# A change to a kernel

A Trainium2 kernel in raw Bass. Each change is traced through the code before it is run; then its result is given, and at the end why.

## The inputs

From the reference program:

~~~python
D_MODEL = 1024
BATCH = 1
SEQ = 512
DEPTH = 2
DEC_BATCH = 8
DEC_SEQ = 4
PAST_LEN = 4096
PAGE_SIZE = 128
D_MIX = D_MODEL
GROUP_WIDTH = D_MIX // 4
HEAD_DIM = 64
CONV_WIDTH = 4
EPS = 1e-6
SSD_WIDTH = GROUP_WIDTH
SSD_HEADS = SSD_WIDTH // HEAD_DIM
SSD_STATE = 64
SSD_GROUPS = 2
SSD_CONV_DIM = SSD_WIDTH + 2 * SSD_GROUPS * SSD_STATE
SSD_CHUNK = 64
RET_WIDTH = GROUP_WIDTH
RET_HEADS = RET_WIDTH // HEAD_DIM
RET_CHUNK = 64
ROPE_BASE = 10000.0
GLA_WIDTH = GROUP_WIDTH
GLA_HEADS = 4
GLA_KEY_WIDTH = GLA_WIDTH // 2
GLA_DK = GLA_KEY_WIDTH // GLA_HEADS
GLA_DV = GLA_WIDTH // GLA_HEADS
GLA_GATE_RANK = 16
GLA_GATE_TEMP = 16.0
GLA_CHUNK = 16
LRU_WIDTH = GROUP_WIDTH
LRU_BLOCKS = LRU_WIDTH // HEAD_DIM
LRU_BLOCK_DIM = HEAD_DIM
LRU_C = 8.0
D_FF = -(-8 * D_MODEL // (3 * 256)) * 256
IN_DIM = sum(IN_WIDTHS)
kernel_name = 'hybrid_parallel_heads_decode_step'
~~~

The reference program's inputs, by name, type and shape:

~~~text
x_prompt: float32 [1, 512, 1024]
x_sample: float32 [8, 4, 1024]
state_ssd_conv: float32 [2, 8, 3, 512]
state_ssd: float32 [2, 8, 4, 64, 64]
state_ret: float32 [2, 8, 4, 64, 64]
state_gla: float32 [2, 8, 4, 32, 64]
state_lru_conv: float32 [2, 8, 3, 256]
state_lru: float32 [2, 8, 256]
norm_mix: float32 [2, 1024]
w_in: float32 [2, 1024, 3092]
ssd_conv_w: float32 [2, 4, 512]
ssd_conv_b: float32 [2, 512]
ssd_dt_bias: float32 [2, 4]
ssd_a_log: float32 [2, 4]
ssd_d: float32 [2, 4]
ssd_norm: float32 [2, 256]
ret_norm: float32 [2, 256]
gla_w_gate2: float32 [2, 16, 128]
gla_b_gate: float32 [2, 128]
gla_norm: float32 [2, 256]
lru_conv_w: float32 [2, 4, 256]
lru_conv_b: float32 [2, 256]
lru_w_a: float32 [2, 4, 64, 64]
lru_b_a: float32 [2, 256]
lru_w_x: float32 [2, 4, 64, 64]
lru_b_x: float32 [2, 256]
lru_lambda: float32 [2, 256]
w_out: float32 [2, 1024, 1024]
norm_ffn: float32 [2, 1024]
w_gate: float32 [2, 1024, 2816]
w_up: float32 [2, 1024, 2816]
w_down: float32 [2, 2816, 1024]
norm_final: float32 [1024]
~~~

## The kernel

This version passes the check below. Parts that the changes do not touch are left out, as marked.

~~~python
from contextlib import ExitStack
import numpy as np
import concourse.bass as bass
from concourse import mybir
ALU = mybir.AluOpType
ACT = mybir.ActivationFunctionType
AX_X = mybir.AxisListType.X
F32 = mybir.dt.float32
F32R = mybir.dt.float32r
P = 128
DM = 1024
KT = DM // P
# ... lines 13 to 17 left out
TOK = SEQ + NS
# ... lines 19 to 23 left out
CH = [(c, c * P, P) for c in range(SEQ // P)] + [(4, SEQ, NS)]
# ... lines 25 to 29 left out
IN_UNITS = [("misc", None), ("xbc", 256), ("xbc", 384), ("xbc", 512), ("xbc", 640), ("lx", 2836), ("lx", 2964),
# ... lines 31 to 34 left out
NIN = len(IN_UNITS)
OUT0 = NIN
FFN0 = OUT0 + KT
GROUP = KT
GU = 2 * GROUP + KT
NGRP = FT // GROUP
REST = FT - NGRP * GROUP
REST0 = FFN0 + NGRP * GU
NUNIT = REST0 + 2 * REST + KT
RING = 3
LU = -(-NUNIT // 6) * 6
PAD = LU - NUNIT
assert GU % RING == 0 and (FFN0 % RING, REST0 % RING) == (0, 0)
OUT_K = [0, 1, 6, 7, 4, 5, 2, 3]
G_SSD, G_RET, G_GLA, G_LRU = 0, 1, 2, 3
def columns(widths):
    at, out = 0, {}
# ... lines 52 to 55 left out
CONST, NCONST = columns([
    ("keep", P), ("after", P), ("centre", P), ("ones", 1),
# ... lines 58 to 63 left out
PARAM, NPARAM = columns([
    ("norm_ffn", 8), ("norm_next", 8), ("ssd_conv_w", 16), ("ssd_conv_b", 4), ("lru_conv_w", 8),
    ("lru_conv_b", 2), ("ssd_d", 2), ("ssd_norm", 2), ("ret_norm", 2), ("gla_norm", 2), ("gla_b", 1),
# ... lines 67 to 69 left out
def at_slot(s, name, *args):
    SLOTS.setdefault(s, []).append((name, *args))
at_slot(2, "dt")
at_slot(4, "gla_gate")
at_slot(7, "gla_cum")
for _c in range(5):
    _late = int(_c == 4)
    at_slot(12 + 2 * _c, "ssd_a", _c)
    at_slot(13 + 2 * _c + _late, "ssd_b", _c)
    at_slot(25 + 2 * _c, "gla_a", _c)
# ... lines 80 to 102 stand in the diff
        self.sem, self.per_layer, self.start = sem, per_layer, start
    def at(self, layer, n):
        return layer * self.per_layer + (self.start + n)
def trunk(nc, weights, params, consts, x, s_ssd, s_ret, s_gla, y, o_conv, o_ssd, o_ret, o_gla, o_lru,
          n_ssd, n_ret, n_gla):
    with ExitStack() as ctx:
        def sb(name, cols, dt=F32, parts=P):
            return ctx.enter_context(nc.sbuf_tensor(name, [parts, *cols], dt))
        def sem(name):
            return ctx.enter_context(nc.semaphore(name))
        def signal(name, per_layer, start=0):
            return Signal(sem(name), per_layer, start)
        h = sb("h", [KT, TOK])
        xh, xl = sb("xh", [KT, TOK], F32R), sb("xl", [KT, TOK], F32R)
        raw = sb("raw", [RING, KT * P])
        wh, wl = sb("wh", [RING, KT * P], F32R), sb("wl", [RING, KT * P], F32R)
# ... lines 119 to 132 left out
        sq_sum = sb("sq_sum", [TOK])
        PT = sq_sum[:, 0:4 * P].rearrange("p (h i) -> p h i", h=4)
        D = sb("D", [4, P])
        kz = sb("kz", [4, P])
        qt = sb("qt", [2, 2, P])
        E = sb("E", [2, P])
        ge = sb("ge", [3, P])
        V, K, Vd = sb("V", [256]), sb("K", [256]), sb("Vd", [256])
        dS = sb("dS", [256])
        S_ssd, S_gla, S_ret = sb("S_ssd", [256]), sb("S_gla", [256]), sb("S_ret", [256])
        S0 = sb("S0", [1024])
        Vx = sb("Vx", [1024 + 2 * TOK])
        S1 = Vx[:, 0:1024]
        sq = Vx[:, 1024:1024 + 2 * TOK].rearrange("p (t n) -> p t n", t=2)
# ... lines 147 to 169 left out
        dense, M = bank[0:3], bank[3:8]
        def cst(name, parts=P, lo=0, n=None):
            at, w = CONST[name]
            return cs[0:parts, at + lo:at + (w if n is None else lo + n)]
        def exact(name, parts=P, lo=0, n=None):
            at, w = EXACT[name]
            return cx[0:parts, at + lo:at + (w if n is None else lo + n)]
        def par(name, i=0, n=1):
            at, _ = PARAM[name]
            return pr[:, at + i:at + i + n]
        def masks(c, name):
            return cst(name + "_s" if c == SAMPLE else name, CH[c][2])
        gain_loaded, consts_loaded, exact_loaded = sem("gain_loaded"), sem("consts_loaded"), sem("exact_loaded")
        x_loaded = [sem(f"x_loaded{i}") for i in range(KT // 2)]
        raw_loaded = [sem(f"raw_loaded{i}") for i in range(RING)]
        hi_done, lo_done = sem("hi_done"), sem("lo_done")
        dense_done = sem("dense_done")
        dense_free = Signal(sem("dense_free"), 2 * LU, 3)
        params_free = signal("params_free", 1, 1)
        params_loaded = signal("params_loaded", 16)
        s0_loaded = signal("s0_loaded", 48)
        stored = sem("stored")
        STORES = 8 * 16
# ... lines 193 to 199 stand in the diff
        rstd_done = signal("rstd_done", 2, 1)
        rs_spread = signal("rs_spread", 2, 1)
        gate_out = signal("gate_out", FT)
        gate_silu = signal("gate_silu", FT)
        act_out = signal("act_out", FT)
        act_hi = signal("act_hi", FT)
        act_lo = signal("act_lo", FT)
        dt_out, dt_turned, sp_in, sp_exp = (signal(n, 1) for n in ("dt_out", "dt_turned", "sp_in", "sp_exp"))
        dt_ready = signal("dt_ready", 1)
        conv_done = signal("conv_done", 6)
        conv_silu = signal("conv_silu", 4)
        ssd_a, ssd_e, ssd_dx, ssd_bin, ssd_b, ssd_s = (
            signal(n, 5) for n in ("ssd_a", "ssd_e", "ssd_dx", "ssd_bin", "ssd_b", "ssd_s"))
        lru_mm, lru_sig, lru_prod, lru_root, lru_free = (
            signal(n, 2) for n in ("lru_mm", "lru_sig", "lru_prod", "lru_root", "lru_free"))
        gla_gmm, gla_ge = signal("gla_gmm", 1), signal("gla_ge", 1)
        gla_diff, gla_exp, gla_pre, gla_a, gla_bin, gla_b, gla_s, gla_o = (
            signal(n, 5) for n in ("gla_diff", "gla_exp", "gla_pre", "gla_a", "gla_bin", "gla_b", "gla_s", "gla_o"))
        rot_in, rot_out = signal("rot_in", 4), signal("rot_out", 2)
        rot_sent = signal("rot_sent", 2 * 4 * 16)
        ret_a, ret_bin, ret_b, ret_s = (signal(n, 5) for n in ("ret_a", "ret_bin", "ret_b", "ret_s"))
        gate_in = signal("gate_in", 8)
        gate_act = signal("gate_act", 8)
        y_out = signal("y_out", 8)
        y_hi = signal("y_hi", 8)
        y_lo = signal("y_lo", 8)
        n_in = signal("n_in", 1)
        n_sq, n_mm, n_mean, n_root, n_rstd = (
            signal(n, 3) for n in ("n_sq", "n_mm", "n_mean", "n_root", "n_rstd"))
        n_spread = signal("n_spread", 6)
        n_used = signal("n_used", 6)
        cent_mm, cent_out = signal("cent_mm", 1), signal("cent_out", 1)
        exact_done = sem("exact_done")
        y_final, y_stored = sem("y_final"), sem("y_stored")
        def operand(k):
            return gh[k // 2][:, k % 2, :], gl[k // 2][:, k % 2, :]
        def samples(row, first, n=SLEN):
# ... lines 237 to 241 left out
        def _(sp):
# ... lines 243 to 249 left out
            with sp.Fori(0, DEPTH * LU // RING) as turn:
                for s in range(RING):
                    sp.wait_ge(lo_done, turn * RING + (s + 1))
                    sp.dma_start(raw[:, s, :], weights[turn * RING + (s + RING)]).then_inc(raw_loaded[s], 16)
            for s in range(RING):
                sp.wait_ge(raw_loaded[s], 16 * (DEPTH * LU // RING + 1))
# ... lines 256 to 261 left out
        def _(pool):
            def split(s, n):
                pool.wait_ge(hi_done, n + 1)
                nc.gpsimd.tensor_tensor(wl[:, s, :], raw[:, s, :], wh[:, s, :].bitcast(F32),
                                        ALU.subtract).then_inc(lo_done, 1)
            for s in range(RING):
                split(s, s)
            with pool.Fori(0, DEPTH * LU // RING) as turn:
                for s in range(RING):
                    split(s, turn * RING + (s + RING))
        @block.scalar
        def _(act):
            a = nc.scalar.activation
            def hi_first(s):
                act.wait_ge(raw_loaded[s], 16)
                a(wh[:, s, :], raw[:, s, :], ACT.Copy).then_inc(hi_done, 1)
            def hi_ahead(layer, u):
                s = u % RING
                act.wait_ge(raw_loaded[s], layer * (16 * LU // RING) + 16 * (u // RING + 2))
                act.wait_ge(dense_done, layer * (2 * LU) + 2 * (u + 1))
                a(wh[:, s, :], raw[:, s, :], ACT.Copy).then_inc(hi_done, 1)
            def hi_ahead_group(layer, g, i):
                s = i % RING
                act.wait_ge(raw_loaded[s], layer * (16 * LU // RING) + g * (16 * GU // RING)
                            + 16 * ((FFN0 + i) // RING + 2))
                act.wait_ge(dense_done, layer * (2 * LU) + g * (2 * GU) + 2 * (FFN0 + i + 1))
                a(wh[:, s, :], raw[:, s, :], ACT.Copy).then_inc(hi_done, 1)
# ... lines 289 to 295 stand in the diff
                act.wait_ge(mean_done.sem, mean_done.at(layer, i + 1))
                a(rstd[:, 0:5], rstd[:, 0:5], ACT.Sqrt).then_inc(root_done.sem, 1)
            act.dma_start(tz[:, 0, 0:KT], consts[:, NCONST:NCONST + KT]).then_inc(gain_loaded, 16)
            for i in range(KT // 2):
                act.dma_start(h[:, 2 * i:2 * i + 2, :], x[:, 2 * i:2 * i + 2, :]).then_inc(x_loaded[i], 16)
            hi_first(0)
            act.wait_ge(gain_loaded, 16)
            for m in range(KT):
                act.wait_ge(x_loaded[m // 2], 16)
                if m >= 3:
# ... lines 306 to 313 stand in the diff
                act.wait_ge(params_free.sem, params_free.at(layer, 0))
                act.dma_start(pr[:], params[layer]).then_inc(params_loaded.sem, 16)
                act.dma_start(S0[:], s_ssd[layer]).then_inc(s0_loaded.sem, 16)
                def dt(_=None):
# ... lines 318 to 327 left out
                def ssd_a_(c):
                    n = CH[c][2]
                    w = NS + NSEQ if c == SAMPLE else P
                    act.wait_ge(ssd_a.sem, ssd_a.at(layer, c + 1))
# ... lines 332 to 336 left out
                def lru_gates(t):
                    act.wait_ge(lru_mm.sem, lru_mm.at(layer, t + 1))
                    if t:
                        act.wait_ge(lru_free.sem, lru_free.at(layer, t))
                    for b in range(2):
                        a(lru_m[:, b * (CW // 2):(b + 1) * (CW // 2)], M[b][:, 0:CW // 2], ACT.Sigmoid,
                          bias=par("lru_b_a", t))
                    for b in range(2):
                        a(lru_g[:, b * (CW // 2):(b + 1) * (CW // 2)], M[2 + b][:, 0:CW // 2], ACT.Sigmoid,
                          bias=par("lru_b_x", t))
                    act.drain()
                    a(lru_a[:, 0:CW], lru_m[:, 0:CW], ACT.Exp, scale=lru_neg[:, t:t + 1])
                    a(lru_u[:, 0:CW], lru_m[:, 0:CW], ACT.Tanh, scale=lru_pos[:, t:t + 1]).then_inc(lru_sig.sem, 1)
                    act.wait_ge(lru_prod.sem, lru_prod.at(layer, t + 1))
                    a(lru_m[:, 0:CW], lru_m[:, 0:CW], ACT.Sqrt).then_inc(lru_root.sem, 1)
                def gla_gate(_=None):
                    act.wait_ge(gla_gmm.sem, gla_gmm.at(layer, 1))
                    for b in range(2):
                        a(tz[:, 0, b * HALF:(b + 1) * HALF], M[b][:, 0:HALF], ACT.Identity, bias=par("gla_b"))
# ... lines 356 to 361 left out
                def gla_pre_(c):
# ... lines 363 to 370 left out
                    a(ge[:, :, 0:n], ge[:, :, 0:n], ACT.Exp, scale=s).then_inc(gla_exp.sem, 1)
                def gla_b_(c):
                    _, off, n = CH[c]
                    act.wait_ge(gla_b.sem, gla_b.at(layer, c + 1))
                    for t in range(2):
                        src = M[2][:, t * P:t * P + n] if c < SAMPLE else M[2 + t][:, 0:n]
                        ins = a(gv[:, t, off:off + n], src, ACT.Copy)
# ... lines 378 to 382 left out
                def norm_root(i, n):
                    act.wait_ge(n_mean.sem, n_mean.at(layer, i + 1))
                    a(rstd[:, 0:n], rstd[:, 0:n], ACT.Sqrt).then_inc(n_root.sem, 1)
                def squares(src):
                    a(sq, src, ACT.Square).then_inc(n_sq.sem, 1)
# ... lines 388 to 410 stand in the diff
                        to, of = slice(32 * q, 32 * q + 32), slice(32 * (q ^ 1), 32 * (q ^ 1) + 32)
# ... lines 412 to 428 stand in the diff
                            gate(u - GATE0, ACT.Gelu_apprx_tanh if name == "ly" else ACT.Silu)
                    for name, *args in SLOTS.get(s, []):
                        if name in stages:
                            stages[name](*args)
                        if (name, *args) == ("ssd_b", SAMPLE):
# ... lines 434 to 437 left out
                            act.dma_start(S0[:, 0:512], s_gla[layer]).then_inc(s0_loaded.sem, 16)
# ... lines 439 to 441 left out
                        if name == "gla_a" and args[0] < SAMPLE:
                            gla_pre_(args[0] + 1)
                        if (name, *args) == ("gla_b", SAMPLE):
                            act.wait_ge(gla_s.sem, gla_s.at(layer, 5))
                            act.dma_start(o_gla[layer], S_gla[:]).then_inc(stored, 16)
                            act.dma_start(n_gla[layer], S1[:, 0:512]).then_inc(stored, 16)
                            act.dma_start(S0[:], s_ret[layer]).then_inc(s0_loaded.sem, 16)
                        if (name, *args) == ("ret_b", SAMPLE):
# ... lines 450 to 455 stand in the diff
                root(layer, 0)
                def ffn_unit(i, count):
# ... lines 458 to 460 left out
                    else:
                        act.wait_ge(act_out.sem, count)
                        a(operand(i // 2)[0], tz[:, 1, :], ACT.Copy).then_inc(act_hi.sem, 1)
# ... lines 464 to 468 left out
                for i in range(2 * REST + KT):
                    hi_ahead(layer, REST0 + i)
# ... lines 471 to 474 left out
                for i in range(PAD):
                    hi_ahead(layer, NUNIT + i)
# ... lines 477 to 479 left out
        def _(dve):
# ... lines 481 to 499 left out
                dve.drain()
            def xl_tile(layer, i, m, gain):
# ... lines 502 to 508 stand in the diff
            v.memset(rstd[:], 1.0)
            dve.drain().then_inc(params_free.sem, 1)
# ... lines 511 to 516 left out
            with dve.Fori(0, DEPTH) as layer:
                def take(u, half):
                    q = 2 * u + half
                    dve.wait_ge(dense_done, layer * (2 * LU) + (q + 1))
                    return dense[q % 3][:, 0:HALF], slice(half * HALF, (half + 1) * HALF)
                def conv(t, half):
                    u, slot = 1 + t, t % 3
                    acc, cols = take(u, half)
                    row = cbuf[:, slot, :]
                    if half == 0:
# ... lines 527 to 530 left out
                        tt(row[:, 3:3 + HALF], acc, rs_bcast[:, cols], ALU.mult).then_inc(dense_free.sem, 1)
# ... lines 532 to 534 left out
                    tt(samples(row, 3), by_sequence(acc[:, n:HALF]), by_sequence(rs_bcast[:, SEQ:TOK]),
                       ALU.mult).then_inc(dense_free.sem, 1)
# ... lines 537 to 548 left out
                def evacuate(u, half):
# ... lines 550 to 554 left out
                    acc, cols = take(u, half)
                    if name == "misc":
                        ins = tt(misc[:, cols], acc[0:64], rs_bcast[0:64, cols], ALU.mult)
                        ins.then_inc(dense_free.sem, 1)
# ... lines 559 to 561 left out
                    if name == "gq":
                        stt(gqkc[:, 0, cols], acc, GDK ** -0.5, rs_bcast[:, cols], ALU.mult,
                            ALU.mult).then_inc(dense_free.sem, 1)
                        return
                    first = [n for n, _ in IN_UNITS].index(name)
                    dst = {"gk": gqkc[:, 1:2, :], "gv": gv, "rk": rk, "rq": rq, "rv": rv, "z": tz, "rg": ret_gate,
                           "gr": tz, "ly": tz}[name][:, u - first, cols]
                    tt(dst, acc, rs_bcast[:, cols], ALU.mult).then_inc(dense_free.sem, 1)
# ... lines 570 to 617 left out
                def ssd_a_(c):
                    _, off, n = CH[c]
                    dve.wait_ge(ssd_a.sem, ssd_a.at(layer, c + 1))
# ... lines 621 to 623 left out
                    tt(qt[:, c % 2, :, 0:n], E[:, :, 0:n], xbc[:, 3, off:off + n].unsqueeze(1).to_broadcast([P, 2, n]),
# ... lines 625 to 635 left out
                def ssd_b_(c):
                    _, off, n = CH[c]
                    dve.wait_ge(ssd_b.sem, ssd_b.at(layer, c + 1))
                    for g in range(2):
                        xs = xbc[:, g, off:off + n]
                        stt(xs, xs, par("ssd_d", g), M[g][:, 0:n], ALU.mult, ALU.add)
                    if c == SAMPLE:
                        dve.wait_ge(s0_loaded.sem, s0_loaded.at(layer, 16))
                        tt(S1.rearrange("p (r b d) -> p r b d", r=2, b=NSEQ),
                           S0[:].rearrange("p (r b d) -> p r b d", r=2, b=NSEQ),
# ... lines 646 to 649 left out
                    else:
                        tt((S_ssd if c == 0 else dS)[:], M[2][:, 0:256], cst("ssd_blocks"), ALU.mult)
                        if c:
                            dve.drain()
                            for r in range(2):
# ... lines 655 to 661 stand in the diff
                    dve.drain()
                    stt(lru_m[:, 0:CW], lru_m[:, 0:CW], 1.0, lru_u[:, 0:CW], ALU.add, ALU.mult).then_inc(lru_prod.sem, 1)
                    v.memset(lru_a[:, SEQ + 2:STREAM - 1:7], 0.0)
                    dve.wait_ge(lru_root.sem, lru_root.at(layer, t + 1))
                    tt(lru_u[:, 0:CW], lru_m[:, 0:CW], lru_g[:, 0:CW], ALU.mult)
                    dve.drain()
                    copy(lru_u[:, SEQ + 2:STREAM - 1:7], par("lru_h0", 8 * t, 8))
                    dve.drain()
                    v.tensor_tensor_scan(hl[:, t, 0:CW], lru_a[:, 0:CW], lru_u[:, 0:CW], 0.0, ALU.mult, ALU.add)
                    dve.drain()
                    copy(lru_last[:, t, 0:1], hl[:, t, SEQ - 1:SEQ])
                    copy(lru_last[:, t, 1:9].unsqueeze(2), samples(hl[:, t, :], 3, 1)).then_inc(lru_free.sem, 1)
                def gla_cum(_=None):
# ... lines 675 to 677 left out
                    for c, off, n in CH:
                        v.tensor_tensor_scan(gqkc[:, 2, off:off + n], cst("reset_s") if c == SAMPLE else cst("ones").to_broadcast([P, n]),
                                             tz[:, 0, off:off + n], 0.0, ALU.mult, ALU.add)
                    dve.drain()
                def gla_pre_(c):
                    _, off, n = CH[c]
                    q, k, cum = (gqkc[:, i, off:off + n] for i in range(3))
                    if c < SAMPLE:
# ... lines 686 to 688 left out
                        tt(ge[:, 0, :].rearrange("p (j i) -> p j i", j=4), ref.to_broadcast([P, 4, 32]), blocks, ALU.subtract)
                        tt(ge[:, 1, :], cum[:, n - 1:n].to_broadcast([P, n]), cum, ALU.subtract)
                        dve.drain()
                        ts(D[:], D[:], CLAMP, None, ALU.min)
                    else:
                        ts(ge[:, 0, 0:n], cum, -1.0, None, ALU.mult)
                        tt(by_sequence(ge[:, 1, 0:n]), by_sequence(cum)[:, :, SLEN - 1:SLEN].to_broadcast([P, NSEQ, SLEN]),
                           by_sequence(cum), ALU.subtract)
                        dve.drain()
                    ts(ge[:, 0, 0:n], ge[:, 0, 0:n], CLAMP, None, ALU.min)
                    copy(ge[:, 2, 0:n], cum)
                    dve.drain().then_inc(gla_diff.sem, 1)
                    dve.wait_ge(gla_exp.sem, gla_exp.at(layer, c + 1))
                    tt(ge[:, 0, 0:n], ge[:, 0, 0:n], k, ALU.mult)
# ... lines 703 to 709 stand in the diff
                    dve.drain().then_inc(gla_pre.sem, 1)
                def gla_a_(c):
                    _, off, n = CH[c]
# ... lines 713 to 723 left out
                    if c < SAMPLE:
                        gla_pre_(c + 1)
                def gla_b_(c):
                    dve.wait_ge(gla_b.sem, gla_b.at(layer, c + 1))
                    if c == SAMPLE:
                        dve.wait_ge(s0_loaded.sem, s0_loaded.at(layer, 32))
                        s1 = S1[:, 0:512]
                        tt(s1.rearrange("p (b d) -> p b d", b=NSEQ), S0[:, 0:512].rearrange("p (b d) -> p b d", b=NSEQ),
# ... lines 732 to 734 left out
                    else:
                        tt((S_gla if c == 0 else dS)[:], M[3][:, 0:256], cst("gla_blocks"), ALU.mult)
                        if c:
                            dve.drain()
                            stt(S_gla[:], S_gla[:], gla_last[:, c % 2, 0:1], dS[:], ALU.mult, ALU.add)
                    dve.drain().then_inc(gla_s.sem, 1)
                def rotate(i):
                    buf, swapped = (rq, sq) if i else (rk[:], rv[:])
# ... lines 743 to 749 left out
                def ret_a_(c):
                    _, off, n = CH[c]
# ... lines 752 to 766 left out
                def ret_b_(c):
                    _, off, n = CH[c]
                    dve.wait_ge(ret_b.sem, ret_b.at(layer, c + 1))
                    if c == SAMPLE:
                        for e in range(2):
                            rows = slice(64 * e, 64 * e + 64)
                            copy(rv[rows, :, off:off + n], M[3 - e][rows, 0:2 * n].rearrange("p (t i) -> p t i", t=2))
                        dve.wait_ge(s0_loaded.sem, s0_loaded.at(layer, 48))
                        for t in range(2):
                            cols = slice(512 * t, 512 * t + 512)
                            stt(S1[:, cols], S0[:, cols], cst("ret_last_s")[:, t:t + 1], M[t][:], ALU.mult, ALU.add)
                    else:
# ... lines 779 to 782 left out
                        if c:
                            dve.drain()
                            for t in range(2):
                                cols = slice(P * t, P * t + P)
# ... lines 787 to 789 left out
                def z_gate(t):
# ... lines 791 to 806 left out
                def low(i, g, t, src):
                    dve.wait_ge(y_hi.sem, y_hi.at(layer, i + 1))
                    tt(gl[g][:, t, :], src, gh[g][:, t, :].bitcast(F32), ALU.subtract).then_inc(y_lo.sem, 1)
# ... lines 810 to 818 left out
                def ssd_norm_(i):
                    dve.wait_ge(n_spread.sem, n_spread.at(layer, 4 + i))
                    for t in range(2):
                        ins = normed(xbc[:, t, :], sample if i else prompt, par("ssd_norm", t),
# ... lines 823 to 832 left out
                def lru_out(t):
# ... lines 834 to 838 left out
                def centre(_=None):
# ... lines 840 to 844 left out
                def ret_norm_(_=None):
                    dve.wait_ge(n_spread.sem, n_spread.at(layer, 6))
                    for t in range(2):
                        normed(rv[:, t, :], prompt, par("ret_norm", t), M[t][:])
                        ins = normed(rv[:, t, :], sample, par("ret_norm", t), M[2][:, t * NS:(t + 1) * NS])
                    ins.then_inc(n_used.sem, 1)
                    dve.drain()
                def ret_out(t):
                    dve.wait_ge(gate_act.sem, gate_act.at(layer, 7 + t))
# ... lines 854 to 860 stand in the diff
                    "lru_out": lru_out, "centre": centre, "ret_stat": lambda: norm_rstd(2, 4, 64),
                    "ret_norm": ret_norm_,
                }
                for s in range(2 * NIN):
# ... lines 865 to 868 left out
                def add_to_h(u, m):
                    for half in range(2):
                        acc, cols = take(u, half)
                        ins = tt(h[:, m, cols], h[:, m, cols], acc, ALU.add)
                        ins.then_inc(dense_free.sem, 1 + (2 * PAD if (u, half) == (NUNIT - 1, 1) else 0))
# ... lines 874 to 881 left out
                new_h(0, OUT0, "norm_ffn")
                def ffn_pair(j, count, taken):
                    dve.drain()
                    for i in range(4):
                        acc, cols = taken(i)
                        tt(tz[:, i // 2, cols], acc, rs_bcast[:, cols], ALU.mult).then_inc(dense_free.sem, 1)
# ... lines 888 to 893 left out
                    hi, lo = operand(j)
                    tt(lo, tz[:, 1, :], hi.bitcast(F32), ALU.subtract).then_inc(act_lo.sem, 1)
                with dve.Fori(0, NGRP) as g:
                    def take_g(i, half):
                        q = 2 * (FFN0 + i) + half
                        dve.wait_ge(dense_done, layer * (2 * LU) + g * (2 * GU) + (q + 1))
                        return dense[q % 3][:, 0:HALF], slice(half * HALF, (half + 1) * HALF)
                    for j in range(GROUP):
                        ffn_pair(j, layer * FT + g * GROUP + (j + 1), lambda i: take_g(2 * j + i // 2, i % 2))
                    for m in range(KT):
                        for half in range(2):
                            acc, cols = take_g(2 * GROUP + m, half)
                            tt(h[:, m, cols], h[:, m, cols], acc, ALU.add).then_inc(dense_free.sem, 1)
# ... lines 907 to 913 left out
        def _(pe):
            mm = nc.tensor.matmul
            def turn(out, src, n_in=P):
                return mm(out, src, exact("ident", n_in, 0, n_in).bitcast(F32), start=True, stop=True)
            def spread(out, c):
                n = CH[c][2]
                mm(out, rstd_hi[0:n, c:c + 1].to_broadcast([n, P]), exact("ident", n, 0, n), start=True, stop=False)
# ... lines 921 to 933 stand in the diff
                for c, off, n in CH:
# ... lines 935 to 959 stand in the diff
                    pe.wait_ge(dt_out.sem, dt_out.at(layer, 1))
                    for c, off, n in CH:
                        ins = mm(M[4][0:n, 4 * c:4 * c + 4], misc[32:36, off:off + n], cx[32:36, 32:36].bitcast(F32),
                                 start=True, stop=True)
                    ins.then_inc(dt_turned.sem, 1)
                def ssd_a_(c):
                    _, off, n = CH[c]
# ... lines 967 to 974 left out
                    for r in range(2):
                        for g in range(2):
                            mm(M[1][64 * g:64 * g + 64, r * P:r * P + w],
                               log_a[0:n, c, 2 * g + r:2 * g + r + 1].to_broadcast([n, 64]),
                               exact("upper" + s_, n).bitcast(F32), start=True, stop=True)
                    mm(M[1][0:n, 256:260], masks(c, "after"), log_a[0:n, c, :], start=True, stop=True)
                    rows4 = M[0][0:n, :].rearrange("p (h i) -> p h i", h=4)[:, :, 0:n]
                    mm(rows4, exact("ident", n, 0, n), exact("neg" + s_, n).unsqueeze(1).to_broadcast([n, 4, n]),
                       start=True, stop=False, skip_group_check=True)
                    for part in parts:
                        mm(rows4, exact("minus" + s_, n), part[0:n, c, :].unsqueeze(2).to_broadcast([n, 4, n]),
                           start=False, stop=False, skip_group_check=True)
                    for hd in range(4):
                        for part in parts:
                            mm(M[0][0:n, hd * P:hd * P + n], part[0:n, c, hd:hd + 1].to_broadcast([n, n]),
                               exact("upper" + s_, n, 0, n), start=False, stop=part is log_a_lo, skip_group_check=True)
                    for g in range(2):
                        rows = slice(64 * g, 64 * g + 64)
# ... lines 993 to 995 left out
                    ins.then_inc(ssd_a.sem, 1)
                def ssd_b_(c):
                    _, off, n = CH[c]
# ... lines 999 to 1008 left out
                    if c < SAMPLE:
                        mm(M[2][:, 0:256], K[0:n, 0:P], Vd[0:n, :], start=True, stop=True).then_inc(ssd_b.sem, 1)
                        return
                    for r in range(2):
                        for g in range(2):
                            rows = slice(64 * g, 64 * g + 64)
# ... lines 1015 to 1019 left out
                    for hd in range(4):
                        g, r = hd // 2, hd % 2
                        ins = mm(M[2 + r][64 * g:64 * g + 64, :], K[0:n, 64 * g:64 * g + 64],
                                 Vx[0:n, 512 * hd:512 * hd + 512], start=True, stop=True)
                    ins.then_inc(ssd_b.sem, 1)
                def lru_gates(t):
                    if t == 0:
                        pe.wait_ge(conv_done.sem, conv_done.at(layer, 6))
                        pe.wait_ge(ssd_s.sem, ssd_s.at(layer, 5))
                    else:
                        pe.wait_ge(lru_sig.sem, lru_sig.at(layer, 1))
                    w = par("lru_w", 0, 512)
                    for i in range(2):
                        for b in range(2):
                            ins = mm(M[2 * i + b][:, 0:CW // 2], w[:, (2 * i + t) * P:(2 * i + t + 1) * P],
                                     lru_x[:, t, b * (CW // 2):(b + 1) * (CW // 2)], start=True, stop=True)
                    ins.then_inc(lru_mm.sem, 1)
                def gla_gate(_=None):
                    pe.wait_ge(params_loaded.sem, params_loaded.at(layer, 16))
                    for b in range(2):
                        ins = mm(M[b][:, 0:HALF], par("gate2", 0, P)[0:16], misc[0:16, b * HALF:(b + 1) * HALF],
                                 start=True, stop=True)
                    ins.then_inc(gla_gmm.sem, 1)
                def gla_a_(c):
                    _, off, n = CH[c]
                    pe.wait_ge(gla_pre.sem, gla_pre.at(layer, c + 1))
                    if c == 0:
                        pe.wait_ge(lru_sig.sem, lru_sig.at(layer, 2))
                    if c < SAMPLE:
                        for j in range(4):
                            for hd in range(4):
                                mm(M[0][32 * j:32 * j + 32, hd * P:(hd + 1) * P], kz[:, hd, 32 * j:32 * j + 32],
# ... lines 1052 to 1058 stand in the diff
                def gla_b_(c):
                    _, off, n = CH[c]
                    pe.wait_ge(gla_bin.sem, gla_bin.at(layer, c + 1))
# ... lines 1062 to 1066 left out
                    for hd in range(4):
                        t, e = hd // 2, hd % 2
                        out = (M[2 + t] if c == SAMPLE else M[2])[64 * e:64 * e + 64]
                        out = out[:, 0:n] if c == SAMPLE else out[:, t * P:t * P + n]
# ... lines 1071 to 1077 stand in the diff
                        return
                    pe.drain()
                    for hd in (0, 2, 1, 3):
                        t, e = hd // 2, hd % 2
# ... lines 1082 to 1088 stand in the diff
                                 Vx[0:n, 512 * hd:512 * hd + 512], start=True, stop=True, tile_position=(0, 32 * hd))
                    ins.then_inc(gla_b.sem, 1)
                def ret_a_(c):
                    _, off, n = CH[c]
# ... lines 1093 to 1098 left out
                    for t in range(2):
                        turn(M[2][0:n, t * P:(t + 1) * P], rk[:, t, off:off + n])
                    for t in range(2):
                        for e in range(2):
                            rows = slice(64 * e, 64 * e + 64)
                            mm(M[e][0:n, t * P:t * P + n], rk[rows, t, off:off + n], rq[rows, t, off:off + n],
                               start=True, stop=True)
                    for t in range(2):
                        ins = turn(M[2][0:n, 256 + t * P:256 + (t + 1) * P], rv[:, t, off:off + n])
                    ins.then_inc(ret_a.sem, 1)
                def ret_b_(c):
                    _, off, n = CH[c]
# ... lines 1111 to 1113 left out
                    for hd in range(4):
                        t, e = hd // 2, hd % 2
                        out = M[3 - e][64 * e:64 * e + 64, t * n:(t + 1) * n] if c == SAMPLE else \
                            M[3][64 * e:64 * e + 64, t * P:t * P + n]
                        mm(out, V[0:n, 64 * hd:64 * hd + 64], PT[0:n, hd, 0:n], start=True, stop=c in (0, SAMPLE),
                           skip_group_check=c > 0)
                        if e and 0 < c < SAMPLE:
                            mm(M[3][:, t * P:t * P + n], S_ret[:, t * P:(t + 1) * P], qt[:, c % 2, t, 0:n],
                               start=False, stop=True, skip_group_check=True)
                        if c == SAMPLE:
                            rows = slice(64 * e, 64 * e + 64)
# ... lines 1125 to 1167 left out
                def ssd_stat(_=None):
                    pe.wait_ge(n_sq.sem, n_sq.at(layer, 2))
                    pe.wait_ge(n_used.sem, n_used.at(layer, 3))
                    for c, off, n in CH:
                        for t in range(2):
                            ins = mm(M[4][0:n, c:c + 1], sq[:, t, off:off + n], cst("ones", P, 0, 1),
                                     start=(t == 0), stop=(t == 1))
                    ins.then_inc(n_mm.sem, 1)
# ... lines 1176 to 1185 left out
                def centre(_=None):
                    pe.wait_ge(ret_s.sem, ret_s.at(layer, 5))
                    for t in range(2):
                        mm(M[t][:], cst("centre"), rv[:, t, 0:SEQ], start=True, stop=True)
                        ins = mm(M[2][:, t * NS:(t + 1) * NS], cst("centre"), rv[:, t, SEQ:TOK], start=True, stop=True)
                    ins.then_inc(cent_mm.sem, 1)
                def ret_norm_(_=None):
# ... lines 1193 to 1198 left out
                stages = {
                    "dt": dt, "ssd_a": ssd_a_, "ssd_b": ssd_b_, "lru_gates": lru_gates, "gla_gate": gla_gate,
                    "gla_a": gla_a_, "gla_b": gla_b_, "ret_a": ret_a_, "ret_b": ret_b_,
                    "gla_stat": lambda: head_stat(0), "gla_norm": gla_norm_, "ssd_stat": ssd_stat,
                    "ssd_norm": ssd_norm_, "centre": centre, "ret_stat": lambda: head_stat(2), "ret_norm": ret_norm_,
                }
                for s in range(2 * NIN):
# ... lines 1206 to 1208 left out
                    unit_half(s // 2, s % 2, x_operand, range(KT), operand_ready)
# ... lines 1210 to 1213 left out
                    if s == 1:
                        spread_rstd(layer, -1)
# ... lines 1216 to 1227 stand in the diff
                square_sums(layer, 0)
                unit_half(FFN0, 1, x_operand, range(KT))
                spread_rstd(layer, 0)
                with pe.Fori(0, NGRP) as g:
                    for i in range(1, GU + 1):
# ... lines 1233 to 1235 left out
                        for half in range(2):
                            q = 2 * (FFN0 + i) + half
                            half_unit(layer * (2 * LU) + g * (2 * GU) + (q + 1), q, i % RING,
                                      layer * LU + g * GU + (FFN0 + i + 1),
                                      operand if 2 * GROUP <= i < GU else x_operand, range(KT), ready)
                for i in range(1, 2 * REST + KT):
# ... lines 1242 to 1244 left out
                    for half in range(2):
                        if i < 2 * REST:
                            unit_half(REST0 + i, half, x_operand, range(KT), ready)
                        else:
                            unit_half(REST0 + i, half, operand, range(REST), ready)
# ... lines 1250 to 1258 left out
        at, w = CONST[name] if name in CONST else EXACT[name]
# ... lines 1260 to 1310 left out
        for u, (_, c) in enumerate(IN_UNITS):
# ... lines 1312 to 1319 left out
        for first in range(0, FT, GROUP):
# ... lines 1321 to 1358 left out
def kernel(**inputs):
# ... lines 1360 to 1378 left out
    args = {k: nc.dram_tensor(k, v.shape, F32, kind="ExternalInput").ap() for k, v in arrays.items()}
    args |= {k: nc.dram_tensor(k, shape, F32, kind="ExternalOutput").ap() for k, shape in outs.items()}
# ... lines 1381 to 1399 left out
~~~

## The check

Each version is built for the chip and then run in the instruction-level simulator with its race detector on. The run must end, and the outputs must be finite and agree with the reference within bounds. A version can fail by a data race, a semaphore race, a deadlock, NaN or inf, wrong values, a read of memory that it has not written, or a refusal by the build. The simulator fills memory that was never written with NaN and refuses most reads of bytes that still belong to an earlier tile.

## Change 1, to the kernel above

~~~diff
--- before.py
+++ after.py
@@ -80,23 +80,28 @@
     at_slot(26 + 2 * _c, "gla_b", _c)
     at_slot(35 + 2 * _c, "ret_a", _c)
     at_slot(36 + 2 * _c + _late, "ret_b", _c)
-at_slot(22, "gla_pre", 0)
+at_slot(21, "gla_pre", 0)
 for _i in range(2):
     at_slot(23 + _i, "lru_gates", _i)
+    at_slot(24 + 2 * _i, "lru_scan", _i)
     at_slot(25 + 4 * _i, "rotate_send", _i)
-    at_slot(27 + 4 * _i, "rotate", _i)
+    at_slot(28 + 4 * _i, "rotate", _i)
     at_slot(36 + 2 * _i, "z_gate", _i)
-    at_slot(40 + _i, "ssd_norm", _i)
+    at_slot(41 + _i, "ssd_norm", _i)
     at_slot(44 + 2 * _i, "gla_out", _i)
     at_slot(48 + _i, "ret_out", _i)
 for _i in range(2):
-    at_slot(41 + 2 * _i, "lru_out", _i)
-at_slot(35, "gla_stat")
+    at_slot(42 + _i, "lru_out", _i)
+at_slot(35, "gla_squares")
+at_slot(36, "gla_stat")
 for _i in range(3):
-    at_slot(36 + _i, "gla_norm", _i)
-at_slot(39, "ssd_stat")
-for _i, _n in enumerate(("centre", "ret_stat", "ret_norm")):
-    at_slot(46 + _i, _n)
+    at_slot(37 + _i, "gla_norm", _i)
+at_slot(39, "ssd_squares")
+at_slot(40, "ssd_stat")
+at_slot(46, "centre")
+at_slot(46, "ret_squares")
+at_slot(47, "ret_stat")
+at_slot(48, "ret_norm")
 SLOTS[48].sort(key=lambda stage: stage[0])
 class Signal:
     def __init__(self, sem, per_layer, start=0):
@@ -193,7 +198,7 @@
         h_new = signal("h_new", 2 * KT)
         h_squared = signal("h_squared", 2 * KT, KT)
         xl_done = signal("xl_done", 2 * KT, KT)
-        sq_added = signal("sq_added", 2 * (KT - 2), KT - 2)
+        sq_added = signal("sq_added", 2 * (KT - 1), KT - 1)
         stat_done = signal("stat_done", 2, 1)
         mean_done = signal("mean_done", 2, 1)
         root_done = signal("root_done", 2, 1)
@@ -289,7 +294,7 @@
             def next_operand(layer, i, m, gain):
                 act.wait_ge(h_new.sem, h_new.at(layer, i * KT + m + 1))
                 if m >= 3:
-                    act.wait_ge(sq_added.sem, sq_added.at(layer, i * (KT - 2) + m - 2))
+                    act.wait_ge(sq_added.sem, sq_added.at(layer, i * (KT - 1) + m - 2))
                 a(sq[:, m % 2, :] if m else sq_sum[:], h[:, m, :], ACT.Square)
                 a(xh[:, m, :], h[:, m, :], ACT.Copy, scale=gain(m)).then_inc(h_squared.sem, 1)
             def root(layer, i):
@@ -306,8 +311,8 @@
                     act.wait_ge(sq_added.sem, m - 2)
                 a(xh[:, m, :], h[:, m, :], ACT.Copy, scale=tz[:, 0, m:m + 1])
                 a(sq[:, m % 2, :] if m else sq_sum[:], h[:, m, :], ACT.Square).then_inc(h_squared.sem, 1)
-                if m in (3, 5):
-                    hi_first(m // 2)
+            for s in range(1, RING):
+                hi_first(s)
             act.wait_ge(mean_done.sem, 1)
             a(rstd[:, 0:5], rstd[:, 0:5], ACT.Sqrt).then_inc(root_done.sem, 1)
             with act.Fori(0, DEPTH) as layer:
@@ -388,23 +393,20 @@
                 def high(i, g, t, src):
                     act.wait_ge(y_out.sem, y_out.at(layer, i + 1))
                     a(gh[g][:, t, :], src, ACT.Copy).then_inc(y_hi.sem, 1)
-                def gla_stat(_=None):
+                def gla_squares(_=None):
                     act.drain()
                     act.wait_ge(rot_out.sem, rot_out.at(layer, 2))
                     squares(gv[:])
-                    norm_root(0, 20)
-                def ssd_stat(_=None):
+                def ssd_squares(_=None):
                     act.wait_ge(n_in.sem, n_in.at(layer, 1))
                     squares(xbc[:, 0:2, :])
-                    norm_root(1, 5)
                 def ssd_norm(i):
                     if i == 1:
                         high(0, G_SSD, 0, xbc[:, 0, :])
                         high(1, G_SSD, 1, xbc[:, 1, :])
-                def ret_stat(_=None):
+                def ret_squares(_=None):
                     act.wait_ge(cent_out.sem, cent_out.at(layer, 1))
                     squares(rv[:])
-                    norm_root(2, 20)
                 def rotate_send(i):
                     act.wait_ge(rot_in.sem, rot_in.at(layer, 2 * i + 2))
                     for q in range(4):
@@ -412,17 +414,19 @@
                         act.dma_start((sq if i else rv)[to], (rq if i else rk)[of]).then_inc(rot_sent.sem, 16)
                 stages = {
                     "dt": dt, "ssd_a": ssd_a_, "lru_gates": lru_gates, "gla_gate": gla_gate, "gla_b": gla_b_,
-                    "z_gate": lambda t: None, "gla_stat": gla_stat, "ssd_stat": ssd_stat, "ssd_norm": ssd_norm,
+                    "gla_squares": gla_squares, "gla_stat": lambda: norm_root(0, 20),
+                    "ssd_squares": ssd_squares, "ssd_stat": lambda: norm_root(1, 5), "ssd_norm": ssd_norm,
                     "lru_out": lambda t: high(2 + t, G_LRU, t, tz[:, t, :]),
                     "gla_out": lambda t: high(4 + t, G_GLA, t, tz[:, t, :]),
                     "ret_out": lambda t: high(6 + t, G_RET, t, rv[:, t, :]),
-                    "ret_stat": ret_stat, "rotate_send": rotate_send, "gla_pre": gla_pre_,
+                    "ret_squares": ret_squares, "ret_stat": lambda: norm_root(2, 20), "rotate_send": rotate_send, "gla_pre": gla_pre_,
                 }
                 for s in range(2 * NIN):
                     u = s // 2
                     if s % 2:
-                        hi_ahead(layer, u)
                         name = IN_UNITS[u][0]
+                        if u < NIN - 1:
+                            hi_ahead(layer, u)
                         if name == "xbc":
                             silu_conv(u - 1)
                         if name in ("z", "rg", "gr", "ly"):
@@ -450,6 +454,7 @@
                             act.wait_ge(ret_s.sem, ret_s.at(layer, 5))
                             act.dma_start(o_ret[layer], S_ret[:]).then_inc(stored, 16)
                             act.dma_start(n_ret[layer], S1).then_inc(stored, 16)
+                hi_ahead(layer, NIN - 1)
                 for m in range(KT):
                     hi_ahead(layer, OUT0 + m)
                     next_operand(layer, 0, m, lambda m: par("norm_ffn", m))
@@ -502,7 +507,7 @@
                 dve.wait_ge(h_squared.sem, h_squared.at(layer, i * KT + m + 1))
                 stt(xl[:, m, :], h[:, m, :], gain, xh[:, m, :].bitcast(F32), ALU.mult,
                     ALU.subtract).then_inc(xl_done.sem, 1)
-                if 0 < m < KT - 1:
+                if m:
                     dve.drain()
                     tt(sq_sum[:], sq_sum[:], sq[:, m % 2, :], ALU.add).then_inc(sq_added.sem, 1)
             v.memset(sp_x[:], 0.0).then_inc(dense_free.sem, 3)
@@ -655,7 +660,7 @@
                                 new, old = (x[:].rearrange("p (g r d) -> p g r d", g=2, r=2)[:, :, r, :] for x in (dS, S_ssd))
                                 stt(old, old, E[:, r, P - 1:P], new, ALU.mult, ALU.add)
                     dve.drain().then_inc(ssd_s.sem, 1)
-                def lru_gates(t):
+                def lru_scan(t):
                     dve.wait_ge(lru_sig.sem, lru_sig.at(layer, t + 1))
                     tt(lru_m[:, 0:CW], lru_a[:, 0:CW], lru_a[:, 0:CW], ALU.mult)
                     tt(lru_g[:, 0:CW], lru_g[:, 0:CW], lru_x[:, t, 0:CW], ALU.mult)
@@ -703,7 +708,7 @@
                     if c < SAMPLE:
                         tt(D[:], D[:], q.unsqueeze(1).to_broadcast([P, 4, P]), ALU.mult)
                     tt(ge[:, 1, 0:n], ge[:, 1, 0:n], k, ALU.mult)
-                    tt(qt[:, c % 2, 0, 0:n], ge[:, 2, 0:n], q, ALU.mult)
+                    tt(qt[:, (c + 1) % 2, 0, 0:n], ge[:, 2, 0:n], q, ALU.mult)
                     dve.drain()
                     tt(kz[:, :, 0:n], ge[:, 0, 0:n].unsqueeze(1).to_broadcast([P, 4, n]),
                        per_head(cst("gla_heads"), P, n), ALU.mult)
@@ -854,7 +859,7 @@
                     tt(rv[:, t, :], rv[:, t, :], ret_gate[:, t, :], ALU.mult).then_inc(y_out.sem, 1)
                     low(6 + t, G_RET, t, rv[:, t, :])
                 stages = {
-                    "dt": dt, "ssd_a": ssd_a_, "ssd_b": ssd_b_, "lru_gates": lru_gates, "gla_cum": gla_cum,
+                    "dt": dt, "ssd_a": ssd_a_, "ssd_b": ssd_b_, "lru_scan": lru_scan, "gla_cum": gla_cum,
                     "gla_pre": gla_pre_, "gla_a": gla_a_, "gla_b": gla_b_, "rotate": rotate, "ret_a": ret_a_,
                     "ret_b": ret_b_, "ret_out": ret_out, "z_gate": z_gate, "gla_stat": lambda: norm_rstd(0, 4, 64), "gla_norm": gla_norm_,
                     "ssd_stat": lambda: norm_rstd(1, 1, 256), "ssd_norm": ssd_norm_, "gla_out": gla_out,
@@ -921,13 +926,9 @@
                 return mm(out, rstd_lo[0:n, c:c + 1].to_broadcast([n, P]), exact("ident", n, 0, n),
                           start=False, stop=True)
             def square_sums(layer, i):
-                pe.wait_ge(sq_added.sem, sq_added.at(layer, (i + 1) * (KT - 2)))
+                pe.wait_ge(sq_added.sem, sq_added.at(layer, (i + 1) * (KT - 1)))
                 for c, off, n in CH:
-                    mm(M[4][0:n, c:c + 1], sq_sum[:, off:off + n], cst("ones", P, 0, 1), start=True, stop=False)
-                    if c == 0:
-                        pe.wait_ge(h_squared.sem, h_squared.at(layer, (i + 1) * KT))
-                    ins = mm(M[4][0:n, c:c + 1], sq[:, (KT - 1) % 2, off:off + n], cst("ones", P, 0, 1),
-                             start=False, stop=True)
+                    ins = mm(M[4][0:n, c:c + 1], sq_sum[:, off:off + n], cst("ones"), start=True, stop=True)
                 ins.then_inc(stat_done.sem, 1)
             def spread_rstd(layer, i):
                 pe.wait_ge(rstd_done.sem, rstd_done.at(layer, i + 1))
@@ -935,25 +936,28 @@
                     ins = spread(M[1][:, 0:n] if c == SAMPLE else M[0][:, off:off + n], c)
                 ins.then_inc(rs_spread.sem, 1)
             with pe.Fori(0, DEPTH) as layer:
-                def half_unit(first, q, slot, n_unit, rhs, ks, before=None, inc=1):
-                    pe.wait_ge(dense_free.sem, first)
-                    if q % 2 == 0:
-                        pe.wait_ge(lo_done, n_unit)
+                def half_unit(first, q, slot, n_unit, rhs, ks, before=None, inc=1, steps=None):
+                    steps = range(len(ks)) if steps is None else steps
+                    if steps[0] == 0:
+                        pe.wait_ge(dense_free.sem, first)
+                        if q % 2 == 0:
+                            pe.wait_ge(lo_done, n_unit)
                     cols = slice(q % 2 * HALF, (q % 2 + 1) * HALF)
                     bank_ = dense[q % 3][:, 0:HALF]
-                    for i, k in enumerate(ks):
+                    for i in steps:
                         if before is not None and q % 2 == 0:
                             before(i)
-                        hi, lo = rhs(k)
+                        hi, lo = rhs(ks[i])
                         w = slice(i * P, (i + 1) * P)
                         for j, (wt, xx) in enumerate(((wh, hi), (wh, lo), (wl, hi))):
                             ins = mm(bank_, wt[:, slot, w], xx[:, cols], start=(i == 0 and j == 0),
                                      stop=(i == len(ks) - 1 and j == 2))
-                    ins.then_inc(dense_done, inc)
-                def unit_half(u, half, rhs, ks, before=None):
+                    if steps[-1] == len(ks) - 1:
+                        ins.then_inc(dense_done, inc)
+                def unit_half(u, half, rhs, ks, before=None, steps=None):
                     q = 2 * u + half
                     half_unit(layer * (2 * LU) + (q + 1), q, u % RING, layer * LU + (u + 1), rhs, ks, before,
-                              1 + (2 * PAD if (u, half) == (NUNIT - 1, 1) else 0))
+                              1 + (2 * PAD if (u, half) == (NUNIT - 1, 1) else 0), steps)
                 def x_operand(k):
                     return xh[:, k, :], xl[:, k, :]
                 def dt(_=None):
@@ -1052,7 +1056,7 @@
                                    D[:, j, :], start=True, stop=True)
                     else:
                         for hd in range(4):
-                            mm(M[0][0:n, hd * P:hd * P + n], kz[:, hd, 0:n], qt[:, c % 2, 0, 0:n], start=True, stop=True)
+                            mm(M[0][0:n, hd * P:hd * P + n], kz[:, hd, 0:n], qt[:, (c + 1) % 2, 0, 0:n], start=True, stop=True)
                     for t in range(2):
                         turn(M[1][0:n, t * P:(t + 1) * P], gv[:, t, off:off + n])
                     turn(M[1][0:n, 256:384], ge[:, 1, 0:n]).then_inc(gla_a.sem, 1)
@@ -1071,7 +1075,7 @@
                         mm(out, V[0:n, 64 * hd:64 * hd + 64], PT[0:n, hd, 0:n], start=True, stop=c in (0, SAMPLE),
                            skip_group_check=c > 0)
                         if e and 0 < c < SAMPLE:
-                            mm(M[2][:, t * P:t * P + n], S_gla[:, t * P:(t + 1) * P], qt[:, c % 2, 0, 0:n],
+                            mm(M[2][:, t * P:t * P + n], S_gla[:, t * P:(t + 1) * P], qt[:, (c + 1) % 2, 0, 0:n],
                                start=False, stop=True, skip_group_check=True)
                     if c < SAMPLE:
                         mm(M[3][:, 0:256], K[0:n, 0:P], V[0:n, :], start=True, stop=True).then_inc(gla_b.sem, 1)
@@ -1082,7 +1086,7 @@
                         rows = slice(32 * hd, 32 * hd + 32)
                         for b in range(NSEQ):
                             cols = slice(SLEN * b, SLEN * (b + 1))
-                            mm(M[2 + t][64 * e:64 * e + 64, cols], S0[rows, 64 * b:64 * b + 64], qt[rows, c % 2, 0, cols],
+                            mm(M[2 + t][64 * e:64 * e + 64, cols], S0[rows, 64 * b:64 * b + 64], qt[rows, (c + 1) % 2, 0, cols],
                                start=False, stop=True, skip_group_check=True, tile_position=(32 * hd, 64 * e))
                     for hd in range(4):
                         ins = mm(M[0][32 * hd:32 * hd + 32, :], K[0:n, 32 * hd:32 * hd + 32],
@@ -1216,12 +1220,14 @@
                     for name, *args in SLOTS.get(s, []):
                         if name in stages:
                             stages[name](*args)
-                for m in range(KT):
-                    def result_ready(i, m=m):
-                        if m == 0 and i % 2 == 0:
-                            pe.wait_ge(y_lo.sem, y_lo.at(layer, i + 2))
+                def result_ready(i):
+                    pe.wait_ge(y_lo.sem, y_lo.at(layer, i + 1))
+                for steps in (range(KT - 2), range(KT - 2, KT)):
                     for half in range(2):
-                        unit_half(OUT0 + m, half, operand, OUT_K, result_ready)
+                        unit_half(OUT0, half, operand, OUT_K, result_ready, steps)
+                for m in range(1, KT):
+                    for half in range(2):
+                        unit_half(OUT0 + m, half, operand, OUT_K)
                 def norm_ready(k):
                     pe.wait_ge(xl_done.sem, xl_done.at(layer, k + 1))
                 unit_half(FFN0, 0, x_operand, range(KT), norm_ready)
~~~

### Trace

1. The hunks in order.
   - SLOTS: gla_pre 0 moves 22→21; lru_scan at 24 and 26; rotate at 28 and 32; ssd_norm at 41, 42; lru_out at 42, 43; the squares stages split from the stat stages; gla_norm at 37..39; ssd_stat at 40; centre and ret_squares at 46.
   - `sq_added`: per layer 2*(KT-1)=14, start 7.
   - `next_operand`: the matching constant.
   - Prologue: hi_first(1), hi_first(2) move after the m loop.
   - ACT stages: squares split from norm_root; hi_ahead(NIN-1) moves after the slot loop.
   - DVE `xl_tile`: adds for m=1..7.
   - DVE lru_gates is renamed lru_scan.
   - gla qt index becomes (c+1)%2 at the DVE write and three PE reads.
   - PE square_sums: one matmul per chunk.
   - half_unit gains steps; OUT0 is split into k ranges 0..5 and 6..7 over both halves.

2. sq_added counts. The prologue adds 7 (m=1..7), matching start 7. Layer L, i=0 begins at 7+14L. `next_operand` at m=3 waits at(layer, i*7+1), the add for m=1 of that pass. sq[:,1] was last read by that add, and m=3 rewrites sq[:,1]. At m=7 the wait is for i*7+5, the add of m=5. The prologue waits m-2: m=3 waits 1, m=7 waits 5. All agree.

3. Can the first square overwrite `sq_sum` (m=0) before its reader finishes? The next pass's m=0 writes sq_sum after h_new, which DVE raises after PE units that follow the previous square_sums. PT also aliases sq_sum, and its last use is ret_b, before OUT0. The chain through dense_done closes this. sq[:,1] for m=1 in the next pass was read by the add for m=7, earlier on DVE than the next h_new. Closed.

4. square_sums waits at(layer,(i+1)*7): 7+14L+7 for i=0, the last add of that pass. The add carries the increment, so sq_sum is complete. The old direct read of sq[:,1] is gone. h_squared was a wait as well; sq_added for m=7 follows DVE's h_squared wait for 8, so it is implied. The new `cst("ones")` has width 1, like `cst("ones", P, 0, 1)`. M[4] writes are start and stop in distinct columns. The prologue call with layer 0, i=-1 waits at(0,0)=7, which equals the prologue's seven adds. Good.

5. Prologue ordering on ACT: hi_first(0), the m loop, hi_first(1), hi_first(2). Does anything in the m loop need hi_done 2 or 3? It waits on x_loaded and sq_added only. DVE's sq_added needs h_squared. sync's raw_loaded for the three slots is independent of hi_done. hi_done order stays 0,1,2. Then `mean_done` is awaited, which PE and DVE make from sq_added. No cycle.

6. hi_ahead order: for u<NIN-1 it remains in odd slots, and hi_ahead(NIN-1) follows the loop. hi_ahead(u) refills slot u%3 for unit u+3, needing dense_done for both halves of u. OUT0 is unit NIN, prepared by hi_ahead(NIN-3), and NIN+1 by hi_ahead(NIN-2). Unit NIN+2 needs hi_ahead(NIN-1), issued after all ACT slot stages. PE reaches OUT0+2 after OUT0, which needs y_lo 8, itself needing ACT's ret_out highs inside the loop. ACT does not wait on PE's OUT0+2 there. Closed. Slots reach 49, so 2*NIN must exceed 49 or stages would be dropped; NIN=25 would do. IN_UNITS is partly left out, but SLOTS[48], [49] existed before.

7. The name move in hi_ahead's hunk: `name` is set before the condition and used after. Same binding.

8. OUT0 steps. Call 1: half 0, steps 0..5, q=2*OUT0. steps[0]==0, so dense_free and lo_done are awaited. result_ready(i) waits y_lo i+1 for i=0..5. Call 2: half 1, steps 0..5, odd q, no before; y_lo 6 is already met. Call 3: half 0, steps 6,7, waits y_lo 7 and 8, continues with start False, and its last step increments dense_done. Call 4: half 1, steps 6,7, increments. The open groups are in different banks, dense[q%3] and dense[(q+1)%3], so the Trainium skill's PSUM page rule about two open groups in one bank is not met. `start=(i == 0 and j == 0)` and `stop=(i == 7 and j == 2)` are right. dense_done order is 0 then 1. `range(...)[0]` and [-1] work. For range(REST) ks[i]=i; OUT_K is a list; fine.

9. dense_free for half 1 before half 0 is finished: the wait is 2L*LU+q+1 with start 3. q=2*OUT0+1 needs the evacuation of q-3 =2*OUT0-2, unit NIN-1 half 0. DVE evacuates this in its slot loop. DVE does not need OUT0 half 0 for it. Closed.

10. y order. y_lo(i+1) counts must match OUT_K=[0,1,6,7,4,5,2,3]: ssd, lru, gla, ret. High/low indices: SSD 0,1; lru 2,3; gla 4,5; ret 6,7. Operand k for group G_LRU=3 is 6,7. DVE order: lows for SSD in ssd_norm(1) at slot 42, lru_out 42 and 43, gla_out 44, 46, ret_out 48, 49. In slot 42 the order of append is ssd_norm(1) from the first loop, then lru_out(0) from the second. ACT: the same. Good.

11. Tight slots. Slot 46 appends: ret_b for c=4 is 36+8+1=45; gla_out(1), centre, ret_squares. ret_a(4) is 43. ACT runs high(5) then ret_squares, waiting cent_out; DVE centre follows gla_out(1), whose low waits y_hi 6. PE centre needs ret_s 5, DVE slot 45. Fine. Slot 48: ret_norm and ret_out(0); the sort by name puts "ret_norm" before "ret_out". ret_squares is at 46, ahead of ret_stat in 47, on PE needing n_sq 3 while ACT has issued it. Fine.

12. gla_squares at 35 on ACT: `squares(gv[:])` writes sq, which is Vx[:,1024:]. S1 is separate. It waits for rot_out 2 from rotate(1) in DVE slot 32. gv is finished by gla_b(4) at 34; act.drain covers ACT's copies. But ret_b uses only Vx at c=4. ssd_squares at 39 overwrites sq, read by PE gla_stat (slot 36, n_mm 1). ACT's norm_root(0) at 36 waits n_mean 1, after n_mm. Closed. ssd_squares vs ret_squares: norm_root(1) at 40. Closed. ssd_squares waits n_in, which DVE raises in z_gate; z_gate(1) is slot 38. Good.

13. rstd: ssd_stat at 40 overwrites it after gla_norm at 37..39. On PE, gla_norm spreads via M banks interleaved with ret_a/ret_b. PE ssd_stat waits n_used 3. DVE gla_norm at 39 gives n_used 3 before slot 40. No cycle.

14. M[4] and M[0..2] sharing in slots 36..48: gla_norm at 37..39 uses a bank by an unseen line; ret_a at 35+2c, ret_b at 36+2c are unchanged in parity. ret_a uses M[0], M[1], M[2]; ret_b M[3]. Old gla_norm at 36,37,38 and ssd_norm at 40,41 shift by one slot, and their bank choices are in left-out lines. If the norms use M[4], they are serial through n_used. ssd_stat writes M[4] after n_used 3, consistent with that choice.

15. lru_scan on DVE, at 24 and 26; PE and ACT lru_gates at 23, 24. PE lru_gates(1) waits lru_sig 1, satisfied by ACT slot 23. ACT lru_gates(0) waits lru_prod 1, from DVE slot 24; ACT's hi_ahead and silu work follows it. DVE before slot 24 needs evacuation of units in slots ≤24. PE in slot 24 runs unit 12 half 0, whose lo_done needs hi_ahead(9) in ACT slot 19. Fine. ACT slot 24: lru_gates(1) waits lru_mm 2 and lru_free 1 (end of DVE slot 24). Then lru_prod 2 is DVE slot 26.
   DVE slot 25 must not need ACT's later work. DVE slot 25 evacuates unit 12 half 1 and runs gla_a(0).

16. gla_a(0) in DVE slot 25: PE gla_a(0) needs lru_sig 2, which ACT raises in slot 24 before its lru_prod 2 wait. DVE then runs gla_pre_(1) inside gla_a_(0), whose text waits `gla_exp` at(layer, c+1)=2. ACT issues gla_pre_(1) in its slot 25 after gla_a, but ACT is blocked in slot 24 at `act.wait_ge(lru_prod.sem, lru_prod.at(layer, 2))`, which only DVE lru_scan(1) at slot 26 raises. DVE is blocked in slot 25 on gla_exp 2. Is lru_scan(1) really at 26? `24 + 2 * _i` gives 26. Does ACT's gla_pre_(1) possibly precede? The printed line is `if name == "gla_a" and args[0] < SAMPLE: gla_pre_(args[0] + 1)` at slot 25, after slot 24's lru_gates(1).

17. Is lru_prod's wait truly within ACT lru_gates? Yes, after the lru_sig increment and before the Sqrt. The in-order ACT queue cannot pass it. DVE order in slot 25: gla_a_(0), with `if c < SAMPLE: gla_pre_(c + 1)`, is unconditional. In the old code DVE's lru_gates(1) sat at 24, before gla_a(0). Now a cycle exists: ACT waits lru_prod 2 ← DVE slot 26 ← DVE slot 25 waits gla_exp 2 ← ACT slot 25.

18. ACT's stage dictionary does contain "lru_gates", so ACT runs it at 24, and no lru_scan name exists there that could move the Sqrt. The gla_exp increment for c=1 is the second in the layer: gla_pre(0) at slot 21 supplies only the first.

19. The remaining place, qt parity: gla c=0 now writes qt[:,1,0], c=4 also index 1, and all PE gla reads use (c+1)%2. ssd's last, c=4, uses qt index 0, so the early gla_pre at 21 avoids it; this agrees.

20. The forecast rests on step 16: the cycle between ACT and DVE occurs on every schedule in layer 0, before any output is stored. The other counts closed. A deadlock is expected.

Verdict before the run: it deadlocks (chance of passing: 4 in 100).

### Result

The version deadlocked.

~~~text
DeadlockException: Deadlock detected!
simulate(): machine quiescent with 46 timeline(s) still parked — deadlock:
  core 0 I-127: parked on SemWait { wait: SyncWait { sync_type: semaphore, id: 110, ant_name: Some("hi_done"), wait_mode: sem_ge_reg, wait_value: None, wait_reg: Some("Pool_tmp_124") }, receive_overhead_ns: 35 }
  core 0 I-1595: parked on SemWait { wait: SyncWait { sync_type: semaphore, id: 153, ant_name: Some("gla_exp"), wait_mode: sem_ge_reg, wait_value: None, wait_reg: Some("DVE_tmp_1408") }, receive_overhead_ns: 7 }
  core 0 I-3880: parked on SemWait { wait: SyncWait { sync_type: semaphore, id: 154, ant_name: Some("gla_pre"), wait_mode: sem_ge_reg, wait_value: None, wait_reg: Some("PE_tmp_3343") }, receive_overhead_ns: 29 }
[cut]
~~~

## Trying a fix

Step 16 found it. The DVE timeline parked on `gla_exp` and the PE timeline parked on `gla_pre` are two of its waiters, and Pool's `hi_done` wait lacks its blocked ACT. The report is cut before any ACT entry. The repair tried here puts `lru_scan(1)` before `gla_a(0)`; slot 24 does, slot 25 would not.

~~~diff
--- before.py
+++ after.py
@@ -84,5 +84,5 @@
 for _i in range(2):
     at_slot(23 + _i, "lru_gates", _i)
-    at_slot(24 + 2 * _i, "lru_scan", _i)
+    at_slot(24, "lru_scan", _i)
     at_slot(25 + 4 * _i, "rotate_send", _i)
     at_slot(28 + 4 * _i, "rotate", _i)
~~~

Both scans now run in slot 24, in order, before DVE enters `gla_a(0)`. ACT's `lru_gates(1)` gets `lru_free` 1 from the first scan and `lru_prod` 2 from the second, then reaches `gla_pre_(1)`. The first scan stays separate and later, as changed. No count or space total moves. The remaining risk is a second fault hidden by the deadlock: the earlier `gla_pre`, the later `rotate` and the shifted norms rest partly on left-out lines. Chance of passing: 77 in 100.

The patched version failed with a data race.

~~~text
RaceCondition: Single-core race (core 0)
WRITE(tz) without proper synchronization with prior op READ(tz) which is DVE instruction #366, but this WRITE is only synchronized with DVE instructions through #365.
Prior Instruction I-1938 : DVE TensorTensor wait:S[y_hi]>=R[DVE_tmp_1932] out=[dt.float32r@gl_lru_set:[[1088, 128], [1, 544]]] in=[dt.float32@tz_set:[[1088, 128], [1, 544]], dt.float32@gh_lru_set:[[1088, 128], [1, 544]]] op=AluOpType.subtract  update:S[y_lo]++1
Current Instruction I-1942 : DVE TensorTensor wait:S[dense_done]>=R[DVE_tmp_1939] out=[dt.float32@tz_set+272:[[1088, 128], [1, 272]]] in=[dt.float32@bank1_set:[[512, 128], [1, 272]], dt.float32@rs_bcast_set+272:[[544, 128], [1, 272]]] op=AluOpType.mult  update:S[dense_free]++1
~~~

### A second try, on top of the first

The first cure worked: no deadlock shows, and a race it hid now does. The prior instruction, I-1938, is the subtract in `low`: it reads `tz_set` at offset 0 and `gh_lru_set`, so it belongs to `lru_out(0)`. The current one, I-1942, is an `evacuate` product written to `tz_set+272`, the second half of the same `tz[:, 0, :]`. Likely it is the first `gr` unit, whose first half was then already written before `lru_out(0)` ran. The line that moves `lru_out(0)` from 41 to 42 set it off; a drain alone would leave those gates overwritten. `lru_out(0)` must return to 41, with `lru_out(1)` at 43 as before. `y_hi` and `y_lo` count SSD first, so `ssd_norm(1)` must precede it, yet follow `ssd_stat` at 40: both norms go to 41.

~~~diff
--- before.py
+++ after.py
@@ -88,9 +88,9 @@
     at_slot(28 + 4 * _i, "rotate", _i)
     at_slot(36 + 2 * _i, "z_gate", _i)
-    at_slot(41 + _i, "ssd_norm", _i)
+    at_slot(41, "ssd_norm", _i)
     at_slot(44 + 2 * _i, "gla_out", _i)
     at_slot(48 + _i, "ret_out", _i)
 for _i in range(2):
-    at_slot(42 + _i, "lru_out", _i)
+    at_slot(41 + 2 * _i, "lru_out", _i)
 at_slot(35, "gla_squares")
 at_slot(36, "gla_stat")
~~~

The `lru_out` slots are again those of the passing kernel, so the last read of `tz[:, 0, :]` comes before the unit that overwrites it, and whatever ordering served there applies again. In slot 41 the appends give `ssd_norm(0)`, `ssd_norm(1)`, `lru_out(0)`, keeping the `y_out` order. The new risk is two norms in one PE slot after `ret_a(3)`: their banks and waits are left out. Another hidden fault is possible too. Chance of passing: 80 in 100.

The patched version passed the check.

The run confirms that both reported faults are gone in the simulator; the patched version was not run on a chip. The patch cures them. It gives up the later slots of `lru_scan(1)`, `lru_out(0)` and `ssd_norm(1)`: they are back at 24, 41 and 41. `ssd_norm(0)` keeps the slot 41 that the change gave it, and `lru_out(1)` was at 43 in every version. The second try guessed at left-out lines for the `gr` unit and the overwritten gates.

## Why change 1 failed

Two rules decide the case, both from the code's waits and each engine's program order. First, an engine blocked in one stage raises nothing of its later stages, so whatever frees it has to precede every wait for those on the other engine. Before the change DVE's `lru_gates(1)` stood in slot 24, ahead of `gla_a_(0)`. The Trainium skill's PSUM page calls the ScalarE and VectorE queues strict FIFO, so a chip would hang too (not run).

Second, a stage that reads a reused buffer has to run before the unit that refills it. The semaphores order the engines, but they do not put a late DVE stage ahead of an evacuation that DVE has already issued. Slot 41 protected `lru_out(0)` before the change. In slot 42 its low part was likely computed from a tile whose first half the next gate had replaced, so wrong values were likely as well as the race. That reading rests on left-out lines of the evacuation and of `IN_UNITS`. The reported pair itself is issued in the right order, the read before the write to the second half; by the message it lacks synchronization between the two.

The trace in hindsight. The forecast of a deadlock was right. Step 16 decided it, and steps 17 and 18 confirm it.

The trace missed the second fault. Step 10 checked the order of `ssd_norm(1)` and `lru_out(0)` in slot 42 and called it good, but did not ask which unit refills `tz` there. So step 20's "The other counts closed" did not make the rest safe.

Step 14 is false in "ret_b M[3]": at `SAMPLE` the outputs are `M[3 - e]`, M[3] and M[2], and DVE also reads `M[t]`, M[0] and M[1].

Step 20's "before any output is stored" is unproven, since ACT lines under `("ssd_b", SAMPLE)` are left out and may start a store. Steps 2 (seven prologue adds), 6 (NIN), 12 (`n_in` from z_gate), 13 and 14 (norm waits and banks) also rested on left-out lines.

The first result settles the ACT/DVE cycle, and the second shows the `tz` reuse. The patched version passes with the split OUT0 groups, the `sq_added` counts, the qt parity, the split squares stages and the later `rotate` unchanged, though no run tested any of these alone.

To carry over. When a stage moves to another slot, list the waits that the other engine's half keeps in the old slot, and check that the moved half does not now sit behind work that needs a later stage of that blocked engine. Then list each buffer that the moved stage reads, and check that no unit refills it before the stage runs, the evacuation in the new slot itself included, and that the next refill is ordered after the stage's last read.
